# A change to a kernel

A Trainium2 kernel in raw Bass. Each change is traced through the code before it is run; then its result is given, and at the end why.

## The inputs

From the reference program:

~~~python
D_MODEL = 1024
BATCH = 1
SEQ = 512
DEPTH = 2
DEC_BATCH = 8
DEC_SEQ = 8
PAST_LEN = 2048
PAGE_SIZE = 128
N_A = DEPTH // 2
N_B = DEPTH - N_A
MEM_W = D_MODEL // 4
H_MEM = 4
MEM_HD = MEM_W // H_MEM
N_MEM = 256
RET_HD = 128
H_RET = (D_MODEL - MEM_W) // RET_HD
RET_W = H_RET * RET_HD
RET_CHUNK = 128
V_HD = 128
H_MLA = (D_MODEL - MEM_W) // V_HD
MLA_W = H_MLA * V_HD
Q_LORA = 384
KV_LORA = 256
NOPE = 128
ROPE = 64
Q_BLOCK = 128
D_FF = 4 * D_MODEL
ROPE_BASE = 10000.0
EPS = 1e-6
kernel_name = 'yoco_retention_mla_memory_decoder_step'
F32 = jnp.float32
~~~

The reference program's inputs, by name, type and shape:

~~~text
x_prompt: float32 [1, 512, 1024]
x_sample: float32 [8, 8, 1024]
mem_prompt: float32 [1, 256, 1024]
state_ret: float32 [1, 8, 6, 128, 128]
cache_mla: float32 [160, 128, 320]
cache_mem_k: float32 [2, 8, 256, 4, 64]
cache_mem_v: float32 [2, 8, 256, 4, 64]
page_table: int32 [8, 16]
a_norm1: float32 [1, 1024]
a_w_in: float32 [1, 1024, 3328]
a_w_out: float32 [1, 1024, 1024]
b_norm1: float32 [1, 1024]
b_w_in: float32 [1, 1024, 640]
b_q_norm: float32 [1, 384]
b_w_qb: float32 [1, 384, 1152]
b_w_out: float32 [1, 1024, 1024]
kv_norm: float32 [1024]
w_dkv: float32 [1024, 320]
kv_a_norm: float32 [256]
w_uk: float32 [6, 256, 128]
w_uv: float32 [6, 256, 128]
mem_norm: float32 [2, 1024]
w_mem_k: float32 [2, 1024, 256]
w_mem_v: float32 [2, 1024, 256]
mlp_norm: float32 [2, 1024]
w_up: float32 [2, 1024, 4096]
w_down: float32 [2, 4096, 1024]
final_norm: float32 [1024]
~~~

## The kernel

This version passes the check below. Parts that the changes do not touch are left out, as marked.

~~~python
from contextlib import ExitStack
import numpy as np
import concourse.bass as bass
from concourse import mybir
F32 = mybir.dt.float32
F32R = mybir.dt.float32r
I32 = mybir.dt.int32
ALU = mybir.AluOpType
ACT = mybir.ActivationFunctionType
AX = mybir.AxisListType.X
P = 128
D = 1024
KD = D // P
SEQ, NB, TS = 512, 8, 8
NS = NB * TS
ROWS = SEQ + NS
HALF = ROWS // 2
RT = SEQ // P
# ... lines 19 to 21 left out
H_MLA, Q_LORA, KV, NOPE, ROPE = 6, 384, 256, 128, 64
CKR = KV + ROPE
D_FF = 4096
PAST, PAGE = 2048, 128
NPAGES = PAST // PAGE
EPS = 1e-6
MLA_SCALE = float(NOPE + ROPE) ** -0.5
MEM_SCALE = float(MEM_HD) ** -0.5
# ... lines 30 to 38 left out
SLOT = [0] + [(1, 2, 3, 0, 4)[(n - 1) % 5] for n in range(1, CHUNKS)]
Z_SIDES = {3: 0, 5: 1, 7: 2, 8: 3}
GROUP = 8
NGROUP = D_FF // (GROUP * P)
# ... lines 43 to 47 left out
M_MLP = [0, 0]
# ... lines 49 to 55 left out
M_END = M_MLP[1] + 2 * GROUP * NGROUP
NRAW = 4
NSPLIT = 2
LAP = 2 * GROUP
G_A1, G_MEM, G_MLP, G_KVN, G_B1, G_FIN, G_BQ, G_KVA = 0, 8, 24, 40, 48, 56, 64, 67
N_GAIN = 69
# ... lines 62 to 64 left out
A_RES = BASE
A_XH = A_RES + ACTS
A_XL = A_XH + ACTS
A_MH = A_XL + ACTS
A_ML = A_MH + ACTS
# ... lines 70 to 74 left out
A_IDENT = A_MROW + DEPTH * 2 * 512 * 4
A_ONES = A_IDENT + 512
A_GAIN = A_ONES + 512
A_VEC = A_GAIN + 288
A_RSTD = A_VEC + 256
A_SS = A_RSTD + TILE
A_SQ = A_SS + TILE
# ... lines 82 to 88 left out
        self.sem, self.n, self.lap, self.i, self.at = sem, 0, 0, None, 0
# ... lines 90 to 100 left out
def build(nc, t, o):
    with ExitStack() as ctx:
# ... lines 103 to 106 left out
        def sem(name):
            return ctx.enter_context(nc.semaphore(name))
        res = sb("res", [P, KD, ROWS], F32, A_RES)
        xh = sb("xh", [P, KD, ROWS], F32R, A_XH)
        xl = sb("xl", [P, KD, ROWS], F32R, A_XL)
        mh = sb("mh", [P, KD, ROWS], F32R, A_MH)
        ml = sb("ml", [P, KD, ROWS], F32R, A_ML)
# ... lines 114 to 118 left out
        ident = sb("ident", [P, P], F32, A_IDENT)
        ones = sb("ones", [P, P], F32, A_ONES)
        gain = sb("gain", [P, N_GAIN], F32, A_GAIN)
        rstd = sb("rstd", [P, ROWS], F32, A_RSTD)
        ss = sb("ss", [P, ROWS], F32, A_SS)
        sq = sb("sq", [P, ROWS], F32, A_SQ)
# ... lines 125 to 217 left out
        ytmp = sb("ytmp", [P, KD, ROWS], F32, A_XH)
        yrow = [sb(f"yrow{n}", [P, D], F32, A_MH + n * D * 4) for n in range(RT + 1)]
        vec = sb("vec", [P, 64], F32, A_VEC)
        ps = ctx.enter_context(nc.psum_tensor("ps", [P, 8, 512], F32))
        def acc(m, n=HALF):
# ... lines 223 to 227 left out
        acc_ready, acc_free = sem("acc_ready"), sem("acc_free")
# ... lines 229 to 232 left out
        sq_ready, sq_used = sem("sq_ready"), sem("sq_used")
        h_hi, h_lo = sem("h_hi"), sem("h_lo")
        ss_ps, std_ready = sem("ss_ps"), sem("std_ready")
        mem_hi, mem_lo = sem("mem_hi"), sem("mem_lo")
        kv_rows_ps, kv_rows = sem("kv_rows_ps"), sem("kv_rows")
        out_dma, y_out = sem("out_dma"), sem("y_out")
# ... lines 239 to 248 left out
        r_rows, r_act, r_dve, r_kv, r_os, r_state, r_o, r_osb = (
            sem(f"r_{n}") for n in ("rows", "act", "dve", "kv", "os", "state", "o", "osb"))
        r_cent, r_sq, r_var, r_std, r_mix, r_hi, r_lo = (
            sem(f"r_{n}") for n in ("cent", "sq", "var", "std", "mix", "hi", "lo"))
# ... lines 253 to 255 left out
        c_tr, c_row = sem("c_tr"), sem("c_row")
        qa_hi, qa_lo, qr_ready = sem("qa_hi"), sem("qa_lo"), sem("qr_ready")
        kv_ps, kv_act, kv_dve = sem("kv_ps"), sem("kv_act"), sem("kv_dve")
        ab_ps, l_q = sem("ab_ps"), sem("l_q")
        u_sc, u_max, u_exp, u_norm, u_tr, u_pt, u_pv, u_hi, u_lo = (
            sem(f"u_{n}") for n in ("sc", "max", "exp", "norm", "tr", "pt", "pv", "hi", "lo"))
        pg_in = [[sem(f"pg_in{n}_{bb}") for bb in range(2)] for n in range(5)]
        uv_in, uvs_in, table_in = sem("uv_in"), sem("uvs_in"), sem("table_in")
        l_tr, l_keys_act, l_keys_dve, l_new, l_probs, l_back, l_sc, l_max, l_exp, l_alpha, l_pv, l_o, l_fin = (
# ... lines 265 to 270 stand in the diff
            return 5 * (n // 4) + 1 + n % 4
        t_order = []
        for n in range(CHUNKS + 2):
            if n < CHUNKS:
                t_order += [("keys", n, u) for u in range(3)]
            if n % 4 == 1 and n < CHUNKS:
                t_order.append(("new", n // 4, 0))
            if n < CHUNKS:
                t_order += [("keys", n, u) for u in (3, 4)]
# ... lines 280 to 285 left out
        def t_done(what):
            kind, n, u = what
            if kind == "keys":
                return (l_keys_dve, n + 1) if u == 3 else (l_keys_act, 4 * n + min(u, 3) + 1)
            return {"new": l_new, "probs": l_probs, "back": l_back}[kind], n + 1
# ... lines 291 to 295 left out
        def _(sp):
            def load(m, src, i=None, k=KD):
                if m >= NRAW or i is not None:
                    sp.wait_ge(wlo_ready, at(m - NRAW + 1, i))
                sp.dma_start(raw[:, m % NRAW, 0:k, :], src).then_inc(w_loaded[m % NRAW], 16)
            sp.dma_start(ident[:, :], t["c_ident"]).then_inc(mem_in, 16)
            for n in range(2):
                sp.dma_start(memrow[:, n, :], t["mem_prompt"][0, P * n:P * n + P, :]).then_inc(mem_in, 16)
# ... lines 304 to 310 left out
            for h in range(H_RET):
                for part in range(4):
                    load(M_Z + 2 + 4 * h + part, wcols(wa, RET_W * part + P * h))
            def out_and_mlp(layer, w_out):
                for j in range(KD):
                    load(M_OUT[layer] + j, wcols(w_out, P * j))
                m0 = M_MLP[layer]
                up, down = t["w_up"][layer], t["w_down"][layer]
                with sp.Fori(0, NGROUP) as i:
                    for j in range(GROUP):
                        load(m0 + j, up[:, bass.ds(i * (GROUP * P) + j * P, P)].rearrange("(k p) n -> p k n", p=P), i)
                    for j in range(KD):
                        load(m0 + GROUP + j, down[bass.ds(i * (GROUP * P), GROUP * P), P * j:P * j + P].rearrange("(k p) n -> p k n", p=P), i)
# ... lines 324 to 327 left out
            sp.wait_ge(wlo_ready, m - NRAW + 1)
            kr_w = t["w_dkv"][:, KV:CKR].rearrange("(k p) n -> p k n", p=P)
            for n in range(2):
                sp.dma_start(raw[:, m % NRAW, :, 64 * n:64 * n + 64], kr_w).then_inc(w_loaded[m % NRAW], 16)
            for j in range(5):
                load(M_BIN + j, wcols(t["b_w_in"][0], P * j))
            sp.wait_ge(acc_ready, M_KV + 3)
            sp.dma_start(table[:, :], t["page_table"].rearrange("(a b) n -> a (b n)", a=1)).then_inc(table_in, 16)
            sp.wait_ge(table_in, 16)
            def load_pages(n):
                for bb in range(2):
                    for g in range(4):
                        e = (2 * (n // 4) + bb) * NPAGES + 4 * (n % 4) + g
                        page = sp.value_load(table[0:1, e:e + 1], min_val=0, max_val=t["cache_mla"].shape[0] - 1)
                        sp.dma_start(pages[SLOT[n]][bb][:, g, :],
# ... lines 343 to 347 left out
            for j in range(H_MLA // 2):
                m = M_QB + H_MLA + j
                sp.wait_ge(wlo_ready, m - NRAW + 1)
                for n in range(2):
                    c = (NOPE + ROPE) * (2 * j + n) + NOPE
                    sp.dma_start(raw[:, m % NRAW, 0:3, 64 * n:64 * n + 64],
                                 wq[:, c:c + 64].rearrange("(k p) n -> p k n", p=P)).then_inc(w_loaded[m % NRAW], 16)
            sp.wait_ge(acc_ready, M_OUT[1])
            sp.wait_ge(wlo_ready, M_OUT[1])
            for n in range(1, CHUNKS):
                before = [x for x in range(n) if SLOT[x] == SLOT[n]]
                if before:
                    sp.wait_ge(l_pv, chunk_step(before[-1]) + 1)
                elif SLOT[n] == 4:
                    sp.wait_ge(out_dma, 16 * (2 * DEPTH + 2))
                    sp.wait_ge(u_sc, MEM_UNITS)
                load_pages(n)
            sp.wait_ge(l_pv, chunk_step(12) + 1)
# ... lines 366 to 375 stand in the diff
        for m in range(M_END):
            total[m % NRAW] += 32 if m in double else 16
            loaded_value[m] = total[m % NRAW]
        def k_tiles(m):
            return 3 if M_QB <= m < M_OUT[1] else KD
        @block.gpsimd
        def _(pool):
            def put(dst, src):
                pool.dma_start(dst, src).then_inc(out_dma, 16)
                n_out[0] += 1
            pool.dma_start(gain[:, :], t["gains"]).then_inc(gain_in, 16)
            pool.dma_start(ones[:, :], t["c_ones"]).then_inc(gain_in, 16)
            pool.wait_ge(xT_ready, 4)
            for dst, name in ((ropeC, "c_ropeC"), (ropeS, "c_ropeS"),
# ... lines 390 to 392 left out
                d = dst[:, :] if len(dst.shape) == 2 else dst[:, :, :]
# ... lines 394 to 412 left out
            for m in range(KD):
                pool.wait_ge(x_hi, m + 1)
                pool.tensor_scalar(t1[:, :], res[:, m, :], gain[:, G_A1 + m:G_A1 + m + 1], None, ALU.mult).then_inc(pool_own, 1)
# ... lines 416 to 435 left out
            for dst, name in ((ropeCb, "c_ropeCb"), (ropeSb, "c_ropeSb"), (diag, "c_diag"), (newmask, "c_newmask")):
                d = dst[:, :] if len(dst.shape) == 2 else dst[:, :, :]
# ... lines 438 to 447 left out
        def _(pe):
            mm = pe.matmul
            def dense(m, hi, lo, n=HALF, i=None, ready=None, k=None, part=None, half=None):
                k = k or k_tiles(m)
                part = part or range(k)
                if 0 in part and half != 1:
                    pe.wait_ge(wlo_ready, at(m + 1, i))
                    if m >= 2 or i is not None:
                        pe.wait_ge(acc_free, at(m - 1, i))
                s = m % NSPLIT
                cols = ((0, 0),) if n != HALF else ((0, 0), (1, HALF)) if half is None else ((half, HALF * half),)
                for kk in part:
                    if ready is not None:
                        pe.wait_ge(ready[0], ready[1](kk))
                    for nth, (w, x) in enumerate(((wh, hi), (wh, lo), (wl, hi))):
# ... lines 463 to 470 stand in the diff
                pe.wait_ge(sq_used, squares)
                for c in range(2):
                    last = mm(ps[:, 4 + c, 0:HALF], ones[:, :], ss[:, HALF * c:HALF * c + HALF], start=True, stop=True)
                last.then_inc(ss_ps, 1)
            pe.wait_ge(mem_in, 16 * 3)
            for n in range(4 + KD + 1):
                b = n % 8
                if n == 4:
                    pe.wait_ge(x_in, 16 * (RT + 1))
                if n >= 8:
                    pe.wait_ge(xT_taken, n - 7)
                if n < 4:
                    for kk in range(2):
                        for r in range(2):
                            last = pe.transpose(ps[:, b, 256 * kk + P * r:256 * kk + P * r + P],
                                                memrow[:, r, P * (2 * n + kk):P * (2 * n + kk) + P], ident[:, :])
                elif n < 4 + KD:
                    for r in range(RT):
                        last = pe.transpose(ps[:, b, P * r:P * r + P], xrow[:, r, P * (n - 4):P * (n - 4) + P], ident[:, :])
                else:
                    for kk in range(KD):
                        last = pe.transpose(ps[:, b, NS * kk:NS * kk + NS], xsrow[:, P * kk:P * kk + P], ident[0:NS, 0:NS])
# ... lines 493 to 495 left out
            pe.wait_ge(sq_used, KD)
            mm(ps[:, 4, 0:NMEM], ones[:, :], ss[:, 0:NMEM], start=True, stop=True).then_inc(ss_ps, 1)
            for layer in range(DEPTH):
                for j in range(4):
                    dense(M_MEM + 4 * layer + j, lambda kk, col, n: mh[:, kk, NMEM * layer:NMEM * layer + n],
                          lambda kk, col, n: ml[:, kk, NMEM * layer:NMEM * layer + n], n=NMEM,
                          ready=(mem_lo, lambda kk: 8 * layer + kk + 1))
            def kv_to_rows(m):
# ... lines 504 to 506 left out
                for r in range(2):
                    last = pe.transpose(ps[:, 6 + m % 2, P * r:P * r + P], src[:, P * r:P * r + P], ident[:, :])
                last.then_inc(kv_rows_ps, 1)
            stats(2 * KD)
            for j in range(2):
                dense(M_Z + j, tiles(xh), tiles(xl), ready=(x_lo, lambda kk: kk + 1) if j == 0 else None)
                for m in range(4 * j, 4 * j + 4):
                    kv_to_rows(m)
            def mem_step(layer, k):
                mb, u0 = mem[layer], MEM_UNITS * layer
                if k == 0:
                    pe.wait_ge(acc_free, M_OUT[layer])
# ... lines 519 to 624 left out
            def ret_rows(h):
                zq, zk, zv = (z[:, h % 2, x, :] for x in range(3))
                pe.wait_ge(acc_free, M_Z + 2 + 4 * h + 3)
# ... lines 628 to 663 left out
            def ret_sums(h):
                pe.wait_ge(r_sq, h + 1)
                for n in range(RT + 1):
                    rows = P if n < RT else NS
                    last = mm(ps[0:rows, 4, n:n + 64], ss[:, P * n:P * n + rows], ones[:, 0:64], start=True, stop=True)
                last.then_inc(r_var, 1)
            def ret_norm(h):
                pe.wait_ge(r_diag, h + 1)
                for c in range(2):
                    last = mm(ps[:, (4, 7)[c], P:P + HALF], ones[:, :], sq[:, HALF * c:HALF * c + HALF], start=True, stop=True)
                last.then_inc(r_inv, 1)
            def z_tile(h, part, middle=None):
                for ks in (range(KD // 2), range(KD // 2, KD)):
                    dense(M_Z + 2 + 4 * h + part, tiles(xh), tiles(xl), part=ks)
# ... lines 678 to 680 left out
            for h in range(1, H_RET):
                for part, (middle, end) in enumerate(((None, ret_rows), (None, ret_kv), (ret_out, ret_cent), (ret_sums, ret_norm))):
                    z_tile(h, part, middle)
                    if (h, part) == (H_RET - 1, 3):
# ... lines 685 to 692 left out
            def out_and_mlp(layer):
                if layer == 0:
                    pe.wait_ge(me_lo, RT)
                    pe.wait_ge(ms_lo, 2)
                    for part in (range(H_RET - 1), range(H_RET - 1, KD)):
                        for j in range(2):
                            dense(M_OUT[0] + j, tiles(mh), tiles(ml), ready=(r_lo, lambda kk: min(kk + 1, H_RET)), part=part)
                else:
                    pe.wait_ge(uv_lo, 1)
                    for j in range(2):
                        dense(M_OUT[1] + j, tiles(mh), tiles(ml), half=1)
                for j in range(2, KD):
                    dense(M_OUT[layer] + j, tiles(mh), tiles(ml))
                x0 = (8, 24)[layer]
                stats((24, 45)[layer])
                m0, h0 = M_MLP[layer], GROUP * NGROUP * layer
                def group(i, base):
# ... lines 710 to 718 stand in the diff
            stats(32)
            for j in range(3):
                dense(M_KV + j, tiles(xh), tiles(xl), ready=(x_lo, lambda kk: 16 + kk + 1) if j == 0 else None)
            stats(34)
            for j in range(5):
                dense(M_BIN + j, tiles(mh), tiles(ml), ready=(mem_lo, lambda kk: 16 + kk + 1) if j == 0 else None)
            pe.wait_ge(std_ready, 5)
            stats(37)
            def qb_tile(n):
                if n < M_OUT[1] - M_QB:
                    dense(M_QB + n, tiles(xh), tiles(xl), ready=(qa_lo, lambda kk: kk + 1) if n == 0 else None)
            mem_samples(1, qb_tile)
            def turn(n):
# ... lines 732 to 737 left out
                if n <= RT:
                    rows = P if n < RT else NS
                    for c in range(2):
                        pe.transpose(ps[0:rows, bank, P * c:P * c + P], cT[:, c, P * n:P * n + rows], ident[:, :])
                    pe.transpose(ps[0:rows, bank, 2 * P:2 * P + 64], krz[0:64, 0, P * n:P * n + rows], ident[0:64, 0:64]).then_inc(c_tr, 1)
                elif n < TURNS:
                    if n == RT + 1:
                        pe.wait_ge(uk_in, 32)
                    for c in range(2):
                        last = pe.transpose(ps[:, bank, P * c:P * c + P], uk[:, c, n - RT - 1, :], ident[:, :])
                    last.then_inc(uk_tr, 1)
            pe.wait_ge(acc_free, M_OUT[1])
# ... lines 750 to 752 left out
            def key_or_value(e):
                if e >= 4:
                    pe.wait_ge((kv_act, kv_dve)[e % 2], (e - 4) // 2 + 1)
                for c in range(2):
                    if e < H_MLA:
                        last = mm(ps[:, e % 4, 0:SEQ], uk[:, c, e, :], cT[:, c, 0:SEQ], start=(c == 0), stop=(c == 1))
                    else:
                        r, half = (e - H_MLA) // 2, (e - H_MLA) % 2
                        last = mm(ps[:, e % 4, 0:3 * P], cT[:, c, P * r:P * r + P],
                                  uv[:, c, 3 * half:3 * half + 3, :].rearrange("p h v -> p (h v)"), start=(c == 0), stop=(c == 1))
# ... lines 763 to 772 left out
            pe.wait_ge(kv_act, ITEMS // 2)
            pe.wait_ge(kv_dve, ITEMS // 2)
            def unit_scores(q):
                if not 0 <= q < UNITS:
                    return
                if q >= 2:
                    pe.wait_ge(u_exp, q - 1)
# ... lines 780 to 790 left out
            def unit_turn(q):
# ... lines 792 to 794 left out
                if q:
                    pe.wait_ge(u_pt, q)
# ... lines 797 to 805 left out
            def unit_values(q):
                if not 0 <= q < UNITS:
                    return
                pe.wait_ge(u_pt, q + 1)
# ... lines 810 to 823 left out
            def turned(kind, n, u=0):
# ... lines 825 to 830 left out
                if kind == "keys":
                    if u in (0, 2):
                        pe.wait_ge(pg_in[SLOT[n]][u // 2], 64 * SLOT[:n + 1].count(SLOT[n]))
                    for g in range(4):
                        bb, k, two = (4 * u + g) // 10, (4 * u + g) % 10 // 2, g % 2
                        rows = pages[SLOT[n]][bb][:, 2 * two:2 * two + 2, :].rearrange("p g n -> p (g n)")
                        last = pe.transpose(ps[:, bank, P * g:P * g + P], rows[:, P * k:P * k + P], ident[:, :])
                elif kind == "probs":
                    s = chunk_step(n)
                    pe.wait_ge(l_exp, s + 1)
                    for g in range(4):
                        last = pe.transpose(ps[:, bank, P * g:P * g + P], sE[:, s % 2, P * g:P * g + P], ident[:, :])
                elif kind == "new":
                    pe.wait_ge(l_exp, 5 * n + 1)
                    last = pe.transpose(ps[0:NEW, bank, 0:P], sE[:, n % 2, 0:NEW], ident[:, :])
                else:
                    pe.wait_ge(l_fin, n + 1)
# ... lines 848 to 850 left out
            def new_scores(n):
# ... lines 852 to 855 left out
                if s:
                    pe.wait_ge(l_exp, s)
# ... lines 858 to 862 left out
            def page_scores(n):
# ... lines 864 to 867 left out
                pe.wait_ge(l_exp, s)
                pe.wait_ge(l_keys_act, 4 * n + 4)
                pe.wait_ge(l_keys_dve, n + 1)
# ... lines 871 to 878 left out
            def new_values(n):
# ... lines 880 to 882 left out
                pe.wait_ge(l_new, pair + 1)
                if s:
                    pe.wait_ge(l_o, s)
# ... lines 886 to 889 left out
            def page_values(n):
# ... lines 891 to 893 left out
                pe.wait_ge(l_probs, n + 1)
                pe.wait_ge(l_o, s)
                for g in range(4):
                    for bb in range(2):
                        last = mm(ps[64 * bb:64 * bb + 64, 7, 0:KV], sPT[:, s % 2, g, 64 * bb:64 * bb + 64], pages[SLOT[n]][bb][:, g, 0:KV],
# ... lines 899 to 922 left out
            pe.wait_ge(ms_lo, 4)
            dense(M_OUT[1], tiles(mh), tiles(ml), half=0)
            turned("back", PAIRS - 1)
            dense(M_OUT[1] + 1, tiles(mh), tiles(ml), half=0)
            pe.wait_ge(uvs_in, 32)
            pe.wait_ge(l_back, PAIRS)
            pe.wait_ge(l_exp, 5 * PAIRS)
            for h in range(H_MLA):
                for c in range(2):
# ... lines 932 to 952 stand in the diff
            def do(ins, count=own):
                ins.then_inc(count.sem, 1)
                count.n += 1
# ... lines 956 to 962 stand in the diff
                if m >= 2 or i is not None:
                    act.wait_ge(acc_ready, at(m - 1, i))
                k = k_tiles(m)
                do(f(wh[:, m % 2, 0:k, :], raw[:, m % NRAW, 0:k, :], ACT.Copy), C[whi_ready])
            def squares(src, n=ROWS):
                if C[sq_ready].n:
                    act.wait_ge(sq_used, C[sq_ready].n)
                do(f(sq[:, 0:n], src, ACT.Square), C[sq_ready])
            def root(nth, width, out, n=HALF):
                act.wait_ge(ss_ps, nth)
                if n == HALF:
                    do(f(halves(out), ps[:, 4:6, 0:HALF], ACT.Sqrt, bias=EPS, scale=1.0 / width), C[std_ready])
                else:
                    do(f(out, ps[:, 4, 0:n], ACT.Sqrt, bias=EPS, scale=1.0 / width), C[std_ready])
            def head(dst, src, g, count):
                do(f(dst, src, ACT.Copy, scale=gain[:, g:g + 1]), count)
# ... lines 979 to 982 left out
            for kk in range(KD):
                act.wait_ge(xT_taken, kk // 2 + 1)
                squares(memT[:, kk, :], NMEM)
                head(mh[:, kk, 0:NMEM], memT[:, kk, :], G_MEM + kk, C[mem_hi])
            w_head(0)
            root(1, D, rstd[:, 0:NMEM], NMEM)
            for kk in range(KD):
                head(mh[:, kk, NMEM:2 * NMEM], memT[:, kk, :], G_MEM + KD + kk, C[mem_hi])
            act.wait_ge(xT_taken, 4 + KD + 1)
            for m in range(M_MEM, M_Z):
                w_head(m + 1)
                squares(res[:, m, :])
                head(xh[:, m, :], res[:, m, :], G_A1 + m, C[x_hi])
            root(2, D, rstd[:, :])
            for j in range(2):
                w_head(M_Z + j + 1)
                for m in range(4 * j, 4 * j + 4):
                    act.wait_ge(kv_rows_ps, m + 1)
                    col = MEM_W * (m % 4 // 2) + P * (m % 2)
                    do(f(mrow[:, m // 4, :, col:col + P], ps[:, 6 + m % 2, 0:2 * P].rearrange("p (r d) -> p r d", r=2), ACT.Copy), C[kv_rows])
            def mem_step(layer, k):
                mb, u0 = mem[layer], 2 * RT * layer
                if k < 2 * RT:
# ... lines 1006 to 1009 left out
                    for b in range(2):
                        do(f(mb["E"][:, k % 2, b, :], ps[:, k % 2, 256 * b:256 * b + 256], ACT.Exp,
                             bias=vec[:, v + 4 + b:v + 5 + b], scale=MEM_SCALE, accum_out=vec[:, v + 8 + b:v + 9 + b]),
# ... lines 1013 to 1023 left out
            def mem_samples(layer, side):
# ... lines 1025 to 1032 left out
                def heads(G):
                    g = G % 2
                    act.wait_ge(ms_otr, G + 1)
                    for a in range(2):
                        for j in range(2):
                            src = ps[64 * a:64 * a + 64, 7, P * j:P * j + P].rearrange("p (b h t) -> p b h t", b=4, h=H_MEM)[:, :, 2 * j + a, :]
                            dst = mh[64 * a:64 * a + 64, 6 + j, SEQ + 32 * g:SEQ + 32 * g + 32].rearrange("p (b t) -> p b t", b=4)
# ... lines 1040 to 1068 left out
            def ret_sums(h):
                act.wait_ge(r_var, h + 1)
                do(f(vec[:, 40:40 + RT], ps[:, 4, 0:RT], ACT.Sqrt, bias=EPS, scale=1.0 / P))
                do(f(vec[0:NS, 40 + RT:41 + RT], ps[0:NS, 4, RT:RT + 1], ACT.Sqrt, bias=EPS, scale=1.0 / P), C[r_std])
            def ret_norm(h):
                act.wait_ge(r_mix, h + 1)
                do(f(mh[:, h, :], t1[:, :], ACT.Copy), C[r_hi])
            def z_tile(h, part, middle=None):
                m = M_Z + 2 + 4 * h + part
# ... lines 1078 to 1080 left out
                if part == 3:
                    act.wait_ge(acc_free, m + 1)
                    do(f(t2[:, :], t1[:, :], ACT.Tanh, scale=0.5), C[gate_tanh])
            mem_samples(0, lambda n: z_tile(0, Z_SIDES[n]) if n in Z_SIDES else None)
            for h in range(1, H_RET):
                for part, (middle, end) in enumerate(((None, ret_rows), (None, ret_kv), (ret_out, ret_cent), (ret_sums, ret_norm))):
                    z_tile(h, part, middle)
                    if (h, part) == (H_RET - 1, 3):
# ... lines 1089 to 1098 left out
            def out_and_mlp(layer, g_next):
                for j in range(KD):
                    if j:
                        w_head(M_OUT[layer] + j + 1)
                    act.wait_ge(acc_free, M_OUT[layer] + j + 1)
                    squares(res[:, j, :])
                    head(xh[:, j, :], res[:, j, :], G_MLP + 8 * layer + j, C[x_hi])
                root((3, 7)[layer], D, rstd[:, :])
                m0 = M_MLP[layer]
                def group(base, i=None):
                    last = i is None
                    for j in range(GROUP):
                        w_head(m0 + base + j + 1, i)
                        act.wait_ge(acc_free, at(m0 + base + j + 1, i))
                        do(f(t2[:, :], t1[:, :], ACT.Square))
                        do(f(mh[:, j, :], t2[:, :], ACT.Copy), C[h_hi])
                    for j in range(KD):
# ... lines 1116 to 1122 stand in the diff
                                head(xh[:, j, :], res[:, j, :], g_next + j, C[x_hi])
                            else:
                                do(f(ytmp[:, j, :], res[:, j, :], ACT.Copy, scale=gain[:, G_FIN + j:G_FIN + j + 1]), C[y_ready])
                with act.Fori(0, NGROUP - 1) as i:
                    for c, lap in ((own, GROUP), (C[whi_ready], LAP), (C[h_hi], GROUP)):
                        c.enter(i, lap)
                    group(0, i)
                for c in (own, C[whi_ready], C[h_hi]):
                    c.leave(NGROUP - 1)
                group(LAP * (NGROUP - 1))
            out_and_mlp(0, G_KVN)
            root(4, D, rstd[:, :])
            for m in range(M_KV, M_QB):
                w_head(m + 1)
                for kk in range(3 * (m - M_KV), min(3 * (m - M_KV) + 3, KD)):
                    head(mh[:, kk, :], res[:, kk, :], G_B1 + kk, C[mem_hi])
                act.wait_ge(acc_free, m + 1)
# ... lines 1140 to 1158 left out
            for e in range(0, ITEMS, 2):
                act.wait_ge(kv_ps, e + 1)
                if e < H_MLA:
                    do(f(kn[:, e, :], ps[:, e % 4, 0:SEQ], ACT.Copy), C[kv_act])
                else:
                    r, half = (e - H_MLA) // 2, (e - H_MLA) % 2
                    do(f(vrowB[:, r, 3 * P * half:3 * P * half + 3 * P], ps[:, e % 4, 0:3 * P], ACT.Copy), C[kv_act])
            def unit_exp(q):
# ... lines 1167 to 1172 left out
                if q < MEM_UNITS:
                    for b in range(2):
                        do(f(mE[:, q % 2, 256 * b:256 * b + 256], ps[:, q % 2, 256 * b:256 * b + 256], ACT.Exp,
                             bias=vec[:, v + 4 + b:v + 5 + b], scale=MEM_SCALE, accum_out=vec[:, v + 8 + b:v + 9 + b]),
# ... lines 1177 to 1199 left out
            def keys(n, u):
# ... lines 1201 to 1206 left out
                do(f(cTs[n % 2][:, 4 * u:4 * u + 4, :], ps[:, 4 + x % 2, :].rearrange("p (g k) -> p g k", g=4), ACT.Copy), C[l_keys_act])
            def new_probs(n):
# ... lines 1209 to 1214 left out
                do(f(sPT[0:NEW, s % 2, 0, :], ps[0:NEW, 4 + x % 2, 0:P], ACT.Copy), C[l_new])
            def sample_exp(s):
                act.wait_ge(l_max, s + 1)
                if s >= 2:
                    old = t_at["new", (s - 2) // 5, 0] if (s - 2) % 5 == 0 else t_at["probs", 4 * ((s - 2) // 5) + (s - 2) % 5 - 1, 0]
                    act.wait_ge(l_tr, old + 1)
                    act.wait_ge(l_o, s - 1)
                width = CHUNK if s % 5 else NEW
                do(f(sE[:, s % 2, 0:width], ps[:, 6, 0:width], ACT.Exp, bias=vec[:, 32 + s % 3:33 + s % 3], scale=MLA_SCALE,
                     accum_out=vec[:, 36 + s % 2:37 + s % 2]), C[l_exp])
                if s % 5:
                    do(f(vec[:, 38 + s % 2:39 + s % 2], vec[:, 32 + (s - 1) % 3:33 + (s - 1) % 3], ACT.Exp,
                         bias=vec[:, 32 + s % 3:33 + s % 3], scale=-1.0), C[l_alpha])
# ... lines 1228 to 1240 left out
                if 0 <= n < CHUNKS and n % 4 == 0:
                    sample_exp(5 * (n // 4))
                unit_exp(2 * n + 1)
                unit_exp(2 * (n + 1))
            unit_values(UNITS - 1)
            act.wait_ge(l_pv, chunk_step(13) + 1)
            w_head(M_OUT[1])
            w_head(M_OUT[1] + 1)
# ... lines 1249 to 1262 stand in the diff
            def do(ins, count=own):
                ins.then_inc(count.sem, 1)
                count.n += 1
                dve.wait_ge(count.sem, count.value())
# ... lines 1267 to 1273 stand in the diff
                dve.wait_ge(whi_ready, at(m + 1, i))
                k = k_tiles(m)
                do(tt(wl[:, m % 2, 0:k, :], raw[:, m % NRAW, 0:k, :], wh[:, m % 2, 0:k, :].bitcast(F32), ALU.subtract), C[wlo_ready])
            def tail(dst, src, g, hi, count):
                do(stt(dst, src, gain[:, g:g + 1], hi.bitcast(F32), ALU.mult, ALU.subtract), count)
            def add_squares(first, n=ROWS):
                dve.wait_ge(sq_ready, C[sq_used].n + 1)
                if first is None:
                    do(tt(ss[:, 0:n], ss[:, 0:n], sq[:, 0:n], ALU.add), C[sq_used])
                else:
                    if first:
                        dve.wait_ge(ss_ps, first)
                    do(copy(ss[:, 0:n], sq[:, 0:n]), C[sq_used])
            def invert(nth, out):
                dve.wait_ge(std_ready, nth)
                do(dve.reciprocal(out, out))
            def scaled(m, out, r):
                dve.wait_ge(acc_ready, m + 1)
                do(tt(halves(out), acc(m), halves(r), ALU.mult), C[acc_free])
# ... lines 1293 to 1295 left out
            def memory_tail(layer, kk):
                dve.wait_ge(mem_hi, KD * layer + kk + 1)
                c = NMEM * layer
                tail(ml[:, kk, c:c + NMEM], memT[:, kk, :], G_MEM + 8 * layer + kk, mh[:, kk, c:c + NMEM], C[mem_lo])
# ... lines 1300 to 1303 left out
            for n in range(4, 4 + KD + 1):
                dve.wait_ge(xT_ready, n + 1)
                if n < 4 + KD:
                    do(copy(res[:, n - 4, 0:SEQ], ps[:, n % 8, :]), C[xT_taken])
                else:
                    do(copy(res[:, :, SEQ:ROWS], ps[:, n % 8, :].rearrange("p (k r) -> p k r", k=KD)), C[xT_taken])
# ... lines 1310 to 1312 left out
            for m in range(M_MEM, M_Z):
# ... lines 1314 to 1317 left out
                dve.wait_ge(acc_ready, m + 1)
                dst = kT[:, m // 4, m % 2, :] if m % 4 < 2 else vT[:, 2 * (m // 4) + m % 2, :]
# ... lines 1320 to 1418 left out
            def ret_kv(h):
# ... lines 1420 to 1425 left out
                for half in range(2):
                    part = s0[:, 4 * half:4 * half + 4, :]
# ... lines 1428 to 1447 left out
            def z_tile(h, part, middle=None):
# ... lines 1449 to 1452 left out
                dst = z[:, h % 2, part, :]
                if part < 2:
                    dve.wait_ge(acc_ready, m + 1)
# ... lines 1456 to 1461 left out
                else:
                    scaled(m, t1[:, :], rstd[:, :])
                    dve.wait_ge(gate_tanh, h + 1)
                    do(stt(dst, t2[:, :], 1.0, t1[:, :], ALU.add, ALU.mult))
            do(dve.memset(sq[NS:P, SEQ:ROWS], 0.0))
# ... lines 1467 to 1469 left out
            for h in range(1, H_RET):
                for part, (middle, end) in enumerate(((None, ret_rows), (None, ret_kv), (ret_out, ret_cent), (ret_sums, ret_norm))):
                    z_tile(h, part, middle)
                    if (h, part) == (H_RET - 1, 3):
# ... lines 1474 to 1483 left out
            def add_residual(m, j, i=None):
                dve.wait_ge(acc_ready, at(m + 1, i))
                do(tt(halves(res[:, j, :]), halves(res[:, j, :]), acc(m), ALU.add), C[acc_free])
            def out_and_mlp(layer, g_next):
                for j in range(KD):
# ... lines 1489 to 1493 left out
                    tail(xl[:, j, :], res[:, j, :], G_MLP + 8 * layer + j, xh[:, j, :], C[x_lo])
                invert((3, 7)[layer], rstd[:, :])
                m0, h0 = M_MLP[layer], GROUP * NGROUP * layer
                def group(base, i=None):
                    last = i is None
                    for j in range(GROUP):
                        m = m0 + base + j
                        w_tail(m + 1, i)
                        dve.wait_ge(acc_ready, at(m + 1, i))
                        do(stt(halves(t1[:, :]), acc(m), 0.0, halves(rstd[:, :]), ALU.max, ALU.mult), C[acc_free])
                        dve.wait_ge(h_hi, at(h0 + base // 2 + j + 1, i, GROUP))
                        do(tt(ml[:, j, :], t2[:, :], mh[:, j, :].bitcast(F32), ALU.subtract), C[h_lo])
                    for j in range(KD):
# ... lines 1507 to 1512 stand in the diff
                            if g_next is not None:
                                dve.wait_ge(x_hi, C[x_lo].n + 1)
                                tail(xl[:, j, :], res[:, j, :], g_next + j, xh[:, j, :], C[x_lo])
                with dve.Fori(0, NGROUP - 1) as i:
                    for c, lap in ((C[wlo_ready], LAP), (C[acc_free], LAP), (C[h_lo], GROUP)):
                        c.enter(i, lap)
                    group(0, i)
                for c in (C[wlo_ready], C[acc_free], C[h_lo]):
                    c.leave(NGROUP - 1)
                group(LAP * (NGROUP - 1))
            out_and_mlp(0, G_KVN)
            invert(4, rstd[:, :])
            def rotary(m, outs, r, signal):
                dve.wait_ge(acc_ready, m + 1)
                do(tt(halves(t1[:, :]), acc(m), halves(ropeCb[:, :]), ALU.mult))
                for a in range(4):
                    b = 32 * (a ^ 1)
                    do(tt(halves(t2[32 * a:32 * a + 32, :]), acc(m)[b:b + 32], halves(ropeSb[b:b + 32, :]), ALU.mult), C[acc_free] if a == 3 else own)
                do(tt(t1[:, :], t1[:, :], t2[:, :], ALU.add))
                for nth, (out, a, b) in enumerate(outs):
                    do(tt(out, t1[a:b, :], r[a:b, :], ALU.mult), signal if nth == len(outs) - 1 else own)
            dve.wait_ge(b_in, 16 * 4)
            for m in range(M_KV, M_QB):
                w_tail(m + 1)
                for kk in range(3 * (m - M_KV), min(3 * (m - M_KV) + 3, KD)):
                    dve.wait_ge(mem_hi, 16 + kk + 1)
                    tail(ml[:, kk, :], res[:, kk, :], G_B1 + kk, mh[:, kk, :], C[mem_lo])
# ... lines 1540 to 1542 left out
                elif m == M_KV + 2:
                    do(dve.memset(krz[:, :, :], 0.0))
                    rotary(m, ((krz[0:64, 0, :], 0, 64), (krz[64:P, 1, :], 64, P)), rstd[:, :], own)
                elif m < M_BIN + 3:
# ... lines 1547 to 1572 left out
            for k in range(ITEMS):
                if k <= RT:
                    rows = P if k < RT else NS
# ... lines 1576 to 1580 left out
                if k % 2:
# ... lines 1582 to 1584 left out
                    else:
                        r, half = (k - H_MLA) // 2, (k - H_MLA) % 2
# ... lines 1587 to 1593 left out
            def latent_queries(half, which, c, count=own):
                rows, src = (slice(0, P), slice(0, P)) if half is None else (slice(64 * half[0], 64 * half[0] + 64), slice(64 * half[1], 64 * half[1] + 64))
# ... lines 1596 to 1620 left out
            def unit_norm(q):
# ... lines 1622 to 1624 left out
                dve.wait_ge(u_exp, q + 1)
# ... lines 1626 to 1633 left out
            def unit_values(q):
                if not 0 <= q < UNITS or (q < MEM_UNITS and q % 2 == 0):
                    return
                dve.wait_ge(u_hi, evicted(q))
# ... lines 1638 to 1669 left out
            def sample_max(s):
# ... lines 1671 to 1677 left out
                else:
                    do(ts(vec[:, 32 + s % 3:33 + s % 3], vec[:, 35:36], -MLA_SCALE, None, ALU.mult), C[l_max])
            def sample_update(s):
                dve.wait_ge(l_pv, s + 1)
                total = vec[:, 36 + s % 2:37 + s % 2]
                if s % 5 == 0:
                    do(copy(vec[:, 40:41], total))
                    do(copy(sA[:, :], ps[:, 7, 0:KV]), C[l_o])
                else:
                    dve.wait_ge(l_alpha, s - s // 5)
                    alpha = vec[:, 38 + s % 2:39 + s % 2]
                    do(stt(vec[:, 40:41], vec[:, 40:41], alpha, total, ALU.mult, ALU.add))
                    do(stt(sA[:, :], sA[:, :], alpha, ps[:, 7, 0:KV], ALU.mult, ALU.add), C[l_o])
                if s % 5 == 4:
                    do(dve.reciprocal(vec[:, 41:42], vec[:, 40:41]))
                    if s >= 5:
                        dve.wait_ge(l_tr, t_at["back", s // 5 - 1, 0] + 1)
                    do(ts(sO[:, :], sA[:, :], vec[:, 41:42], None, ALU.mult), C[l_fin])
# ... lines 1696 to 1713 left out
                    back(n // 4 - 1)
                unit_max(2 * (n + 1))
            probs(CHUNKS - 1)
            unit_values(UNITS - 1)
            w_tail(M_OUT[1])
            sample_update(chunk_step(CHUNKS - 1))
            w_tail(M_OUT[1] + 1)
            back(PAIRS - 1)
            dve.wait_ge(uv_hi, 1)
# ... lines 1723 to 1735 stand in the diff
        pos = np.concatenate([np.arange(SEQ), np.tile(PAST + np.arange(TS), NB)]).astype(f)
        inv = (f(10000.0) ** (-np.arange(half, dtype=f) / f(half))).astype(f)
        ang = (pos[None, :] * inv[:, None]).astype(f)
        cos, sin = np.cos(ang).astype(f), np.sin(ang).astype(f)
        return np.tile(np.concatenate([cos, cos]), (heads, 1)), np.tile(np.concatenate([sin, -sin]), (heads, 1))
    c = {}
    c["c_ident"] = np.eye(P, dtype=f)
    c["c_ones"] = np.ones((P, P), f)
    c["c_cent"] = (np.eye(P) - 1.0 / P).astype(f)
# ... lines 1745 to 1770 left out
_OUTS = [("y_p", (1, SEQ, D)), ("y_s", (NB, TS, D)), ("ret_p", (1, 1, H_RET, P, P)), ("ckr_p", (1, SEQ, CKR)),
# ... lines 1772 to 1787 left out
~~~

## The check

Each version is built for the chip and then run in the instruction-level simulator with its race detector on. The run must end, and the outputs must be finite and agree with the reference within bounds. A version can fail by a data race, a semaphore race, a deadlock, NaN or inf, wrong values, a read of memory that it has not written, or a refusal by the build. The simulator fills memory that was never written with NaN and refuses most reads of bytes that still belong to an earlier tile. The race detector takes semaphore waits and drains, with what follows from them, as order. Queue order serves between TensorE's matmuls and transposes, except in the row-tile case below; on another engine it does not order a compute instruction's write after an earlier compute instruction's read, whatever the distance. It also counts as data races, when nothing orders them, two engines on one PSUM bank and 32-partition quadrant, reads included; two matmuls from different row tiles of one tiling mode into one bank and quadrant; and two Pool instructions in which different Q7 cores both read or both write the same 16 partitions, the cores being counted from each operand's start partition. A wait on an engine's compute instruction covers its earlier compute instructions. Most reads of SBUF or PSUM bytes last written under another tensor's name are refused, padding included.

## Change 1, to the kernel above

~~~diff
--- before.py
+++ after.py
@@ -265,6 +265,7 @@
             sem(f"l_{n}") for n in ("tr", "keys_act", "keys_dve", "new", "probs", "back", "sc", "max", "exp", "alpha", "pv", "o", "fin"))
         uv_ps, uv_hi, uv_lo = sem("uv_ps"), sem("uv_hi"), sem("uv_lo")
         y_ready, y_rms, y_inv, y_tr, y_row_act, y_row_dve = sem("y_ready"), sem("y_rms"), sem("y_inv"), sem("y_tr"), sem("y_row_act"), sem("y_row_dve")
+        left_ready, y_res, y_sq, y_ss, y_out_act = sem("left_ready"), sem("y_res"), sem("y_sq"), sem("y_ss"), sem("y_out_act")
         block = ctx.enter_context(nc.Block())
         n_out = [0]
         def chunk_step(n):
@@ -366,10 +367,10 @@
             out_and_mlp(1, t["b_w_out"][0])
             for n in range(RT + 1):
                 sp.wait_ge(y_row_dve, n + 1)
-                sp.wait_ge(y_row_act, n + 1)
                 dst = o["y_p"][0, P * n:P * n + P, :] if n < RT else o["y_s"].rearrange("b t d -> (b t) d")
-                sp.dma_start(dst, yrow[n][0:P if n < RT else NS, :]).then_inc(y_out, 16)
+                sp.dma_start(dst[:, 0:512], yrow[n][0:P if n < RT else NS, 0:512]).then_inc(y_out, 16)
             sp.wait_ge(y_out, 16 * (RT + 1))
+            sp.wait_ge(y_out_act, 16 * (RT + 1))
         loaded_value = {}
         double = {M_KV + 2} | {M_QB + H_MLA + j for j in range(H_MLA // 2)}
         total = [0] * NRAW
@@ -463,8 +464,8 @@
                         for c, col in cols:
                             last = mm(ps[:, 2 * (m % 2) + c, 0:n], w[:, s, kk, :], x(kk, col, n),
                                       start=(kk == 0 and nth == 0), stop=(kk == k - 1 and nth == 2))
-                if k - 1 in part and half != 0:
-                    last.then_inc(acc_ready, 1)
+                if k - 1 in part:
+                    last.then_inc(left_ready if half == 0 else acc_ready, 1)
             def tiles(a):
                 return lambda kk, col, n: a[:, kk, col:col + n]
             def stats(squares):
@@ -710,9 +711,11 @@
                     for j in range(GROUP):
                         dense(m0 + base + j, tiles(xh), tiles(xl), i=i, k=KD,
                               ready=(x_lo, lambda kk: x0 + kk + 1) if j == 0 else None)
-                    for j in range(KD):
+                    for j in range(KD - 1):
                         dense(m0 + base + GROUP + j, tiles(mh), tiles(ml), i=i, k=KD,
                               ready=(h_lo, lambda kk: at(h0 + base // 2 + kk + 1, i, GROUP)) if j == 0 else None)
+                    for half in range(2):
+                        dense(m0 + base + LAP - 1, tiles(mh), tiles(ml), i=i, k=KD, half=half)
                 with pe.Fori(0, NGROUP) as i:
                     group(i, 0)
             out_and_mlp(0)
@@ -932,21 +935,22 @@
                     last = mm(ps[:, 6, NS * h:NS * h + NS], uvs[:, c, h, :], ols[:, c, h, :], start=(c == 0), stop=(c == 1))
             last.then_inc(uv_ps, 1)
             out_and_mlp(1)
-            pe.wait_ge(sq_used, 53)
-            for r in range(RT + 1):
-                rows = P if r < RT else NS
-                last = mm(ps[0:rows, 7, 64 * r:64 * r + 64], ss[:, P * r:P * r + rows], ones[:, 0:64], start=True, stop=True)
-            last.then_inc(ss_ps, 1)
-            pe.wait_ge(acc_free, M_END)
-            pe.wait_ge(y_ready, KD)
-            for n in range(2 * (RT + 1)):
-                r, g = n // 2, n % 2
-                rows = P if r < RT else NS
-                if n >= 7:
-                    pe.wait_ge((y_row_dve, y_row_act)[(n - 7) % 2], (n - 7) // 2 + 1)
-                for j in range(4):
-                    last = pe.transpose(ps[0:rows, n % 7, P * j:P * j + P], ytmp[:, 4 * g + j, P * r:P * r + rows], ident[:, :])
-                last.then_inc(y_tr, 1)
+            for first, stop in ((0, 2), (2, RT + 1)):
+                pe.wait_ge(y_ss, 1 if first == 0 else 2)
+                for r in range(first, stop):
+                    rows = P if r < RT else NS
+                    last = mm(ps[0:rows, 7, 64 * r:64 * r + 64], ss[:, P * r:P * r + rows], ones[:, 0:64], start=True, stop=True)
+                last.then_inc(ss_ps, 1)
+                pe.wait_ge(acc_free, M_END - 1 if first == 0 else M_END)
+                pe.wait_ge(y_ready, KD if first == 0 else KD + 1)
+                for n in range(2 * first, 2 * stop):
+                    r, g = n // 2, n % 2
+                    rows = P if r < RT else NS
+                    if n >= 7:
+                        pe.wait_ge((y_row_dve, y_row_act)[(n - 7) % 2], (n - 7) // 2 + 1)
+                    for j in range(4):
+                        last = pe.transpose(ps[0:rows, (n + 4) % 7, P * j:P * j + P], ytmp[:, 4 * g + j, P * r:P * r + rows], ident[:, :])
+                    last.then_inc(y_tr, 1)
         @block.scalar
         def _(act):
             own = Count(act_own)
@@ -956,7 +960,7 @@
                 act.wait_ge(count.sem, count.value())
             C = {s: Count(s) for s in (whi_ready, x_hi, sq_ready, h_hi, std_ready, mem_hi, kv_rows, gate_tanh, me_exp, me_pt,
                                        me_hi, ms_exp, ms_pt, ms_hi, r_act, r_os, r_osb, r_sq, r_std, r_hi, qa_hi,
-                                       kv_act, u_exp, u_pt, u_hi, l_keys_act, l_new, l_exp, l_alpha, uv_hi, y_ready, y_rms, y_row_act)}
+                                       kv_act, u_exp, u_pt, u_hi, l_keys_act, l_new, l_exp, l_alpha, uv_hi, y_ready, y_rms, y_row_act, y_sq)}
             f = act.activation
             def w_head(m, i=None):
                 act.wait_ge(w_loaded[m % NRAW], at(loaded_value[m], i, 16 * LAP // NRAW))
@@ -1116,7 +1120,15 @@
                         m = m0 + base + GROUP + j
                         if m + 1 < M_END:
                             w_head(m + 1, i)
-                        if last:
+                        if last and m == M_END - 1:
+                            for c in range(2):
+                                part = slice(HALF * c, HALF * c + HALF)
+                                act.wait_ge(y_res, c + 1)
+                                if c == 0:
+                                    act.wait_ge(sq_used, C[sq_ready].n)
+                                do(f(sq[:, part], res[:, j, part], ACT.Square), C[y_sq])
+                                do(f(ytmp[:, j, part], res[:, j, part], ACT.Copy, scale=gain[:, G_FIN + j:G_FIN + j + 1]), C[y_ready])
+                        elif last:
                             act.wait_ge(acc_free, m + 1)
                             squares(res[:, j, :])
                             if g_next is not None:
@@ -1249,14 +1261,19 @@
             act.wait_ge(uv_ps, 1)
             do(f(mh[:, 0:H_MLA, SEQ:ROWS], ps[:, 6, 0:H_MLA * NS].rearrange("p (h r) -> p h r", h=H_MLA), ACT.Copy), C[uv_hi])
             out_and_mlp(1, None)
-            act.wait_ge(ss_ps, 8)
-            do(f(vec[:, 48:48 + RT], ps[:, 7, 0:64 * RT:64], ACT.Sqrt, bias=EPS, scale=1.0 / D))
-            do(f(vec[0:NS, 48 + RT:49 + RT], ps[0:NS, 7, 64 * RT:64 * RT + 1], ACT.Sqrt, bias=EPS, scale=1.0 / D), C[y_rms])
-            act.wait_ge(y_inv, 1)
-            for r in range(RT + 1):
-                rows = P if r < RT else NS
-                act.wait_ge(y_tr, 2 * r + 2)
-                do(f(yrow[r][0:rows, 512:D], ps[0:rows, (2 * r + 1) % 7, :], ACT.Copy, scale=vec[0:rows, 56 + r:57 + r]), C[y_row_act])
+            for first, stop in ((0, 2), (2, RT + 1)):
+                act.wait_ge(ss_ps, 8 if first == 0 else 9)
+                full = min(stop, RT)
+                do(f(vec[:, 48 + first:48 + full], ps[:, 7, 64 * first:64 * full:64], ACT.Sqrt, bias=EPS, scale=1.0 / D), own if first else C[y_rms])
+                if first:
+                    do(f(vec[0:NS, 48 + RT:49 + RT], ps[0:NS, 7, 64 * RT:64 * RT + 1], ACT.Sqrt, bias=EPS, scale=1.0 / D), C[y_rms])
+                act.wait_ge(y_inv, 1 if first == 0 else 2)
+                for r in range(first, stop):
+                    rows = P if r < RT else NS
+                    act.wait_ge(y_tr, 2 * r + 2)
+                    do(f(yrow[r][0:rows, 512:D], ps[0:rows, (2 * r + 5) % 7, :], ACT.Copy, scale=vec[0:rows, 56 + r:57 + r]), C[y_row_act])
+                    dst = o["y_p"][0, P * r:P * r + P, 512:D] if r < RT else o["y_s"].rearrange("b t d -> (b t) d")[:, 512:D]
+                    act.dma_start(dst, yrow[r][0:rows, 512:D]).then_inc(y_out_act, 16)
         @block.vector
         def _(dve):
             own = Count(dve_own)
@@ -1267,7 +1284,7 @@
             C = {s: Count(s) for s in (wlo_ready, acc_free, xT_taken, sq_used, mem_lo, x_lo, h_lo,
                                        me_max, me_norm, me_lo, ms_q, ms_kT, ms_max, ms_o, ms_lo, r_dve, r_state, r_diag, r_mix, r_lo,
                                        c_done, c_row, qa_lo, qr_ready, uk_T, kv_dve, l_q, u_max, u_norm, u_lo,
-                                       l_keys_dve, l_probs, l_back, l_max, l_o, l_fin, uv_lo, y_inv, y_row_dve)}
+                                       l_keys_dve, l_probs, l_back, l_max, l_o, l_fin, uv_lo, y_inv, y_row_dve, y_res, y_ss)}
             C[x_lo].n = KD
             tt, stt, ts, copy = dve.tensor_tensor, dve.scalar_tensor_tensor, dve.tensor_scalar, dve.tensor_copy
             def w_tail(m, i=None):
@@ -1507,6 +1524,14 @@
                         m = m0 + base + GROUP + j
                         if m + 1 < M_END:
                             w_tail(m + 1, i)
+                        if last and m == M_END - 1:
+                            for c in range(2):
+                                dve.wait_ge(*((acc_ready, M_END) if c else (left_ready, 2 * NGROUP + 2)))
+                                part = slice(HALF * c, HALF * c + HALF)
+                                do(tt(res[:, j, part], res[:, j, part], ps[:, 2 * (m % 2) + c, 0:HALF], ALU.add), C[y_res])
+                                dve.wait_ge(y_sq, c + 1)
+                                do(tt(ss[:, part], ss[:, part], sq[:, part], ALU.add), C[y_ss])
+                            continue
                         add_residual(m, j, i)
                         if last:
                             add_squares((3, 7)[layer] if j == 0 else None)
@@ -1723,13 +1748,16 @@
             do(tt(ml[:, 0:H_MLA, SEQ:ROWS], ps[:, 6, 0:H_MLA * NS].rearrange("p (h r) -> p h r", h=H_MLA),
                   mh[:, 0:H_MLA, SEQ:ROWS].bitcast(F32), ALU.subtract), C[uv_lo])
             out_and_mlp(1, None)
-            dve.wait_ge(y_rms, 1)
-            do(dve.reciprocal(vec[:, 56:56 + RT], vec[:, 48:48 + RT]))
-            do(dve.reciprocal(vec[0:NS, 56 + RT:57 + RT], vec[0:NS, 48 + RT:49 + RT]), C[y_inv])
-            for r in range(RT + 1):
-                rows = P if r < RT else NS
-                dve.wait_ge(y_tr, 2 * r + 1)
-                do(ts(yrow[r][0:rows, 0:512], ps[0:rows, 2 * r % 7, :], vec[0:rows, 56 + r:57 + r], None, ALU.mult), C[y_row_dve])
+            for first, stop in ((0, 2), (2, RT + 1)):
+                dve.wait_ge(y_rms, 1 if first == 0 else 2)
+                full = min(stop, RT)
+                do(dve.reciprocal(vec[:, 56 + first:56 + full], vec[:, 48 + first:48 + full]), own if first else C[y_inv])
+                if first:
+                    do(dve.reciprocal(vec[0:NS, 56 + RT:57 + RT], vec[0:NS, 48 + RT:49 + RT]), C[y_inv])
+                for r in range(first, stop):
+                    rows = P if r < RT else NS
+                    dve.wait_ge(y_tr, 2 * r + 1)
+                    do(ts(yrow[r][0:rows, 0:512], ps[0:rows, (2 * r + 4) % 7, :], vec[0:rows, 56 + r:57 + r], None, ALU.mult), C[y_row_dve])
 def constants():
     f = np.float32
     def rope_tables(half, heads):
~~~

### Trace

1. The diff, hunk by hunk.
- Semaphores `left_ready`, `y_res`, `y_sq`, `y_ss`, `y_out_act` are added.
- SP stores only columns 0:512 of each `yrow` and waits `y_out_act` as well.
- `dense` now increments `left_ready` for `half == 0`, otherwise `acc_ready`.
- The last down tile of every MLP group is issued as two halves on PE.
- PE's tail becomes two phases, rows r = 0..1 and 2..4. Each has `ones` matmuls into bank 7, then transposes into bank `(n + 4) % 7`.
- ACT registers `y_sq`. For the last tile it squares and scales by halves of 288 columns.
- ACT's tail becomes two phases, each with a Sqrt from bank 7, evictions and DMAs of columns 512:D.
- DVE registers `y_res` and `y_ss`. Its last tile becomes a per-half residual add with `continue`.
- DVE's tail becomes two phases of reciprocals and evictions.

2. Tile numbers. M_MEM is 0, and the loops `range(M_MEM, M_Z)` index 8 res tiles, so M_Z = 8. Then M_OUT[0] = 8+2+24 = 34, M_MLP[0] = 42, M_KV = 106, M_BIN = 109, M_QB = 114, M_OUT[1] = 114+9 = 123, M_MLP[1] = 131 and M_END = 195. These follow from the printed loops. The last tile is m = 194, which is even, so its halves lie in banks 0 and 1.

3. Does DVE wait for the right count of `left_ready`? The wait is `(left_ready, 2 * NGROUP + 2)` = 10. Layer 0's MLP gives 4. The two `half=0` calls on M_OUT[1] and M_OUT[1]+1 give 2, and layer 1's MLP gives 4. The tenth increment is the left half of tile 194. Count and moment agree.

4. Does splitting the last tile disturb the weight slots or accumulators? `half=0` takes the waits on `wlo_ready` and `acc_free`, since the test is `half != 1`. `half=1` follows it on PE and signals `acc_ready` once. So `acc_ready` still counts one per tile, and ACT's slot reuse in `act.wait_ge(acc_ready, at(m - 1, i))` still covers both halves. No fault there.

5. Half c = 0 of tile 194. DVE adds bank 0 into `res[:, 7, 0:288]` while PE may be writing bank 1; the banks differ. `y_res` becomes 1. ACT waits for it and also for `sq_used` to reach its own count of squares, so `sq` is free. It writes `sq[:, 0:288]` and `y_sq` becomes 1. DVE adds into `ss[:, 0:288]` and `y_ss` becomes 1. ACT writes `ytmp` and `y_ready` becomes 7+1 = 8. Nothing is loose here.

6. PE phase 0. `y_ss` >= 1; the matmuls for r = 0, 1 read `ss[:, 0:256]`, inside the finished half, and write bank 7 columns 0..127; `ss_ps` becomes 8. `acc_free` >= 194 holds after tile 193, and `y_ready` >= 8 holds. Transposes n = 0..3 go to banks 4, 5, 6, 0. Bank 0's reader, the residual add, precedes `y_ss` = 1. Bank 1 is still DVE's for c = 1 and is not touched. `ytmp` columns 0..255 are read while ACT writes 288..575. Disjoint.

7. Half c = 1, and what follows on ACT. DVE waits `acc_ready` 195, adds from bank 1, and `y_res` becomes 2. ACT squares (`y_sq` = 2), then copies to `ytmp` (`y_ready` = 9), and only then leaves `out_and_mlp` for `act.wait_ge(ss_ps, 8 ...)` and the Sqrt that reads `ps[:, 7, 64 * first:64 * full:64]`, bank 7, columns 0 and 64. DVE, after `y_sq` = 2, adds into `ss` and raises `y_ss` to 2.

8. May PE's phase 1 touch bank 7 before that Sqrt is finished? PE's next lines after n = 3 are `pe.wait_ge(y_ss, 1 if first == 0 else 2)` and then `mm(ps[0:rows, 7, 64 * r:64 * r + 64], ...)` for r = 2, 3, 4. The chain behind `y_ss` = 2 reaches back to ACT's Square of c = 1 through `y_sq` = 2. The first Sqrt stands after that Square and after the `ytmp` copy on ACT. No wait on `y_rms`, `y_inv`, `y_row_act` or `y_row_dve` stands between PE's phase 0 and these matmuls. The only such wait is at n >= 7, later.

9. Consequence. The Sqrt waits only for `ss_ps` >= 8, which precedes phase 1. So ACT's read of bank 7 on all four quadrants and PE's writes of bank 7 columns 128.. have no order in either direction. Columns differ, but the Trainium skill's PSUM page says two engines collide on a bank and quadrant whichever columns they touch. In time they are also close: DVE's 288-column add against ACT's 288-column copy. This is an unordered pair on one bank.

10. Now the rest of PE phase 1: `pe.wait_ge(acc_free, ... M_END)` = 195. Who gives the 195th? `add_residual` increments `C[acc_free]`, but for m = 194 DVE takes the new branch, which increments `y_res` and `y_ss` and then does `continue`. Each earlier tile gives one (ACT's waits use `acc_free` at m+1), so the total stops at 194. PE would stay at that wait, no transposes n = 4..9 follow, and ACT, DVE and SP wait for `y_tr` and the rows. That is a hang, but it lies after the phase 1 matmuls of step 8, and ACT's Sqrt still runs.

11. Remaining places. Second-phase Sqrt waits `ss_ps` 9, after the matmuls. Reciprocals use vec 56..57, then 58..60, with `y_inv` 1 and 2. Banks for n = 7, 8, 9 are 4, 5, 6, freed by n = 0, 1, 2, which the row waits cover. `yrow` overlays `mh` and the start of `ml` (5 x 4096 = 20480 against 18432 bytes). Its first writes come after DVE's `acc_ready` 195 or ACT's `y_res` 2, so PE's last moving reads are over. ACT's DMA follows a `do` that waits for the eviction. SP's and ACT's column ranges are disjoint. Operands are legal for their engines.

12. Weighing. Two faults stand: the unordered bank 7 pair (PE's phase 1 statistics matmuls against ACT's first Sqrt), and the `acc_free` wait for 195 that never comes. Neither depends on the schedule, since in every run the ordering graph lacks the edge and the `acc_free` total stops at 194. The race's accesses both execute without the missing increment, and PE meets its matmuls before the dead wait. The forecast is a data race reported first, with the hang behind it as the main alternative.

Verdict before the run: it fails with a data race (chance of passing: 2 in 100).

### Result

The version failed with a data race.

~~~text
PsumBankConflict: PSUM bank conflict (core 0): Activation READ(ps) and the earlier PE WRITE(ps) both use PSUM bank 7, partitions 0-31, and nothing orders them: the earlier instruction is PE instruction #10578 and engine Activation is only synchronized with PE instructions through #10560.
Prior Instruction I-9638 :  PE Matmult out=[dt.float32@ps_set+3776:[[4096, 128], [1, 64]]] in=[dt.float32@ones_60_set:[[128, 128], [1, 64]], dt.float32@ss_63_set+384:[[576, 128], [1, 128]]] start_tensor_calc=True stop_tensor_calc=True tile_size=(128, 128) tile_position=(0, 0) 
Current Instruction I-12007 : ACT Activation wait:S[ss_ps]>=8 out=[dt.float32@vec_156_set+48:[[64, 128], [1, 2]]] in=[dt.float32@ps_set+3584:[[4096, 128], [64, 2]], 0.000001, 0.0009765625, 0] func=ActivationFunctionType.Sqrt  update:S[y_rms]++1
~~~

## Trying a fix

Steps 8 and 9 found this fault: PE #10578, a phase 1 `ones` matmul at `ps` offset 3776 (column 192, r = 3), meets the Sqrt guarded only by `ss_ps` >= 8, PE ordered through #10560. Step 10's unreachable `acc_free` 195 needs mending too.

~~~diff
--- before.py
+++ after.py
@@ -938,9 +938,11 @@
             for first, stop in ((0, 2), (2, RT + 1)):
                 pe.wait_ge(y_ss, 1 if first == 0 else 2)
+                if first:
+                    pe.wait_ge(y_rms, 1)
                 for r in range(first, stop):
                     rows = P if r < RT else NS
                     last = mm(ps[0:rows, 7, 64 * r:64 * r + 64], ss[:, P * r:P * r + rows], ones[:, 0:64], start=True, stop=True)
                 last.then_inc(ss_ps, 1)
-                pe.wait_ge(acc_free, M_END - 1 if first == 0 else M_END)
+                pe.wait_ge(acc_free, M_END - 1)
                 pe.wait_ge(y_ready, KD if first == 0 else KD + 1)
                 for n in range(2 * first, 2 * stop):
~~~

`y_rms` 1 completes after the first Sqrt, so bank 7 is free before the phase 1 matmuls. That Sqrt needs only `ss_ps` 8, so no cycle forms. `acc_free` 194 is reachable, and `y_ss` 2 already orders the residual add's read of bank 1 before PE's transpose n = 4. Row waits cover banks 4 to 6. The remaining risk is a fault in the second phase or output DMAs that this run never reached; none shows in the printed lines. Chance of passing: 90 in 100.

The patched version passed the check.

The pass bears out both edits together. Neither was tested alone, and the patched version was not run on a chip. The `y_rms` wait cures the bank fault by giving up the overlap of the second-phase sums with ACT's first Sqrt. The phases, split tile and ACT stores stay. The `acc_free` hang could also be mended in DVE's new branch, with an increment after its second residual add.

## Why change 1 failed

The deciding rule, from the check and the PSUM page, is that two engines need an order on one bank and quadrant, whatever the columns. In the old kernel all bank 7 sums preceded one `ss_ps` increment, and both Sqrts followed it.

The second fault has its own rule: a wait for a total is met only if that many increments are still made. Before the change, `add_residual` made the last one for `acc_free`.

By the PSUM page, overlap on a chip raises `PSUM_COLLISION` and the reader mostly gets wrong data, so harm is possible there (not run).

The trace in hindsight. Step 8 decided it, finding no `y_rms` wait before the second-phase matmuls, and step 9 named the pair. Recounted: M_END = 131 + 64 = 195, `left_ready` 4 + 2 + 4 = 10, transposes 7 to 9 in banks 4, 5, 6. The second fault of step 10, PE's wait for an `acc_free` of 195 that stops at 194, is absent from the patched version, where the count is the same but PE waits for `M_END - 1`. The failing run stopped at the race, so the hang itself was not run. The result settles which fault is met first. The tile bases and the one `acc_free` per earlier tile were inferred from printed loops and waits, since some of their defining lines are left out.

To carry over. When a one-pass reduction through a PSUM bank is split into phases, check that the second phase's writes are ordered with the first phase's reader on another engine wherever both touch one bank and quadrant, even at other columns, and recount each increment that a new `continue` skips.
